# A change to a kernel

A Trainium2 kernel in raw Bass. Each change is traced through the code before it is run; then its result is given, and at the end why.

## The inputs

From the reference program:

~~~python
D_MODEL = 1024
BATCH = 1
SEQ = 1024
DEPTH = 1
DEC_BATCH = 8
DEC_SEQ = 1
PAST_LEN = 4096
PAGE_SIZE = 128
D_MIX = D_MODEL
NSA_WIDTH = D_MIX // 2
SSM_WIDTH = D_MIX - NSA_WIDTH
HEAD_DIM = 64
N_HEADS = NSA_WIDTH // HEAD_DIM
N_KV = 2
GQA = N_HEADS // N_KV
KV_WIDTH = N_KV * HEAD_DIM
N_BRANCH = 3
CMP_BLOCK = 32
SEL_BLOCK = 64
CMP_PER_SEL = SEL_BLOCK // CMP_BLOCK
N_SEL = 16
WINDOW = 512
WIN_QBLOCK = 128
SEL_QCHUNK = 32
SSM_GROUP = 16
N_SSM_GROUPS = SSM_WIDTH // SSM_GROUP
SSM_STATE = 64
N_BUCKETS = 32
MAX_DISTANCE = 128
N_MEM = 256
MEM_HEADS = 4
MEM_HEAD_DIM = 128
MEM_WIDTH = MEM_HEADS * MEM_HEAD_DIM
D_FF = -(-(8 * D_MODEL) // (3 * 256)) * 256
EPS = 1e-6
NEG = -1e30
TINY = 1e-30
FORCE = 1e4
SCALE = HEAD_DIM ** -0.5
MEM_SCALE = MEM_HEAD_DIM ** -0.5
OFF_KVC = NSA_WIDTH
OFF_KVS = OFF_KVC + 2 * KV_WIDTH
OFF_KVW = OFF_KVS + 2 * KV_WIDTH
OFF_GATE = OFF_KVW + 2 * KV_WIDTH
OFF_U = OFF_GATE + N_HEADS * N_BRANCH
IN_COLS = OFF_U + SSM_WIDTH
~~~

The reference program's inputs, by name, type and shape:

~~~text
x_prompt: float32 [1, 1024, 1024]
x_sample: float32 [8, 1, 1024]
cache_kv_cmp: float32 [1, 320, 128, 2, 2, 64]
cache_kv_sel: float32 [1, 320, 128, 2, 2, 64]
cache_kv_win: float32 [1, 8, 512, 2, 2, 64]
state_ssm_re: float32 [1, 8, 32, 64]
state_ssm_im: float32 [1, 8, 32, 64]
cache_mem_kv: float32 [1, 8, 256, 2, 4, 128]
page_table: int32 [8, 32]
mem_prompt: float32 [1, 256, 1024]
w_in: float32 [1, 1024, 1816]
w_out: float32 [1, 1024, 1024]
norm_g: float32 [1, 6, 1024]
grp_norm_g: float32 [1, 1024]
cmp_pos: float32 [1, 2, 32, 64]
cmp_proj: float32 [1, 2, 64, 64]
rel_bias: float32 [32, 8]
ssm_a_re: float32 [1, 32, 64]
ssm_a_im: float32 [1, 32, 64]
ssm_b_re: float32 [1, 32, 64, 16]
ssm_b_im: float32 [1, 32, 64, 16]
ssm_c_re: float32 [1, 32, 16, 64]
ssm_c_im: float32 [1, 32, 16, 64]
ssm_d: float32 [1, 512]
ssm_log_dt: float32 [1, 32]
glu_w: float32 [1, 512, 512]
glu_b: float32 [1, 512]
mem_norm_g: float32 [1, 1024]
xq: float32 [1, 1024, 512]
xkv: float32 [1, 1024, 1024]
xo: float32 [1, 512, 1024]
ffn_wi: float32 [1, 1024, 5632]
ffn_wo: float32 [1, 2816, 1024]
~~~

## The kernel

This version passes the check below. Parts that the changes do not touch are left out, as marked.

~~~python
from contextlib import ExitStack
from math import log, pi
import numpy as np
import concourse.bass as bass
from concourse import mybir
F32 = mybir.dt.float32
F32R = mybir.dt.float32r
I32 = mybir.dt.int32
U32 = mybir.dt.uint32
ALU = mybir.AluOpType
ACT = mybir.ActivationFunctionType
X = mybir.AxisListType.X
P = 128
D = 1024
KD = D // P
T = 1024
NT = T // P
DB = 8
TC = T + DB
# ... lines 20 to 49 left out
XH = 4
NM = 256
EPS = 1e-6
TINY = 1e-30
SC = HD ** -0.5
NEG = -1e30 / SC
FLOOR = -1e20 / SC
XSC = P ** -0.5
# ... lines 58 to 91 left out
TAIL = [("glu", 0), ("gT", 0), ("gT", 1), ("gT", 2)] + [("n0", i) for i in range(4)]
TAIL += [("glu", 1), ("gT", 3)] + [("n0", i) for i in range(4, NT)]
TAIL += [("wT", b) for b in range(DB)] + [("gT", 4), "wS", ("gT", 5), ("glu", 2), "wP", ("gT", 6), "wO", ("gT", 7), ("glu", 3)]
TAIL += [("gT", n) for n in range(8, 2 * DB)]
KV_AT = {4: 1, 8: 2, 13: 3, 18: 5, 22: 6, 26: 7}
# ... lines 97 to 102 stand in the diff
        if i <= NT:
            order.append((f"b{n}", i))
        if i == 1:
            order.append(("rs", n))
        if i >= LAG:
            order.append((f"f{n}", i - LAG))
    return order
def psum_plan():
    order = ["par"] + [("n1", i) for i in range(NT + 1)] + ["C", "h0"]
    order += [("in", m, c) for m in range(4, 6) for c in range(2)]
    order += [("mn", i) for i in range(2)]
    order += [("in", m, c) for m in range(6, 8) for c in range(2)]
    order += [("mk", c) for c in range(8)]
    order += [("SA", 0)]
    for j in range(NPAIR):
        order += ([("SA", j + 1)] if j + 1 < NPAIR else []) + [("SB", j)]
# ... lines 119 to 124 left out
    order += ["ys", "st"] + [("sst", q) for q in range(4)]
    n = len(attention_units())
    for a in range(n + AHEAD + 1):
        if a < n:
            order.append(("SC", a))
        if AHEAD <= a < n + AHEAD:
            order.append(("TR", a - AHEAD))
        if a > AHEAD:
            order.append(("PV", a - AHEAD - 1))
        order += BETWEEN.get(a, [])
    for key in TAIL:
        order += [key + (0,), key + (1,)] if key[0] == "glu" else [key]
    order += ["gS"] + [("ss", c) for c in range(2)] + ["gP", "gO", "oT0", "oT1"]
    order += [("n0", NT)]
    order += [("wo", m, c) for m in range(8) for c in range(2)]
# ... lines 140 to 150 stand in the diff
        if item[0] == "o":
            order += [("wf", item[1], item[2] + n, c) for n in range(2) for c in range(2)]
        else:
            order += [item + (c,) for c in range(2)]
    order += [("b3", i) for i in range(NT + 1)]
    return {k: n for n, k in enumerate(order)}
def hymba_step(nc, x_prompt, x_sample, cache_kv_cmp, cache_kv_sel, cache_kv_win, state_ssm_re, state_ssm_im,
               cache_mem_kv, page_table, mem_prompt, w_in, w_out, norm_g, grp_norm_g, cmp_pos, cmp_proj,
               rel_bias, ssm_a_re, ssm_a_im, ssm_b_re, ssm_b_im, ssm_c_re, ssm_c_im, ssm_d, ssm_log_dt,
               glu_w, glu_b, mem_norm_g, xq, xkv, xo, ffn_wi, ffn_wo,
               y_prompt, y_sample, p_kv_cmp, p_kv_sel, p_kv_win, p_ssm_re, p_ssm_im, p_mem_kv,
               s_kv_cmp, s_kv_sel, s_kv_win, s_ssm_re, s_ssm_im):
    U = psum_plan()
    AT = attention_units()
    ctx = ExitStack()
    with ctx:
        def sb(name, shape, dt=F32):
            return ctx.enter_context(nc.sbuf_tensor(name, shape, dt))
        def sem(name):
            return ctx.enter_context(nc.semaphore(name))
# ... lines 171 to 182 left out
        st = sb("st", [P, 64])
# ... lines 184 to 202 left out
        A = sb("A", [P, 49504])
        def at(first, *shape):
            n = int(np.prod(shape))
            v = A[:, first:first + n]
            if len(shape) == 2:
                v = v.rearrange("p (a b) -> p a b", b=shape[1])
            elif len(shape) == 3:
                v = v.rearrange("p (a b c) -> p a b c", b=shape[1], c=shape[2])
            elif len(shape) == 4:
                v = v.rearrange("p (a b c d) -> p a b c d", b=shape[1], c=shape[2], d=shape[3])
            return v
# ... lines 214 to 231 left out
        NS = 4
# ... lines 233 to 273 left out
        BT = at(18464, NH, T)
# ... lines 275 to 309 left out
        yT = at(37152, KD, TC)
        q2T = at(26720, XH, TC)
        mkv = at(30848, 2, D)
        mkT = at(46432, XH, NM)
        grow = at(45408, D)
        tb = at(45408, 4, D)
        ysum = [None, at(18496, TC), at(45408, TC)]
# ... lines 317 to 330 stand in the diff
        hL = exact("hL", 9216, KD, TC)
        hRaw = exact("hRaw", 9216, KD, TC, dt=F32)
        gH = exact("gH", 26720, FG, TC)
        gL = exact("gL", 26720 + FG * TC, FG, TC)
        gRaw = exact("gRaw", 26720 + FG * TC, FG, TC, dt=F32)
        wRaw = exact("wRaw", 33056, NS, KD * P, dt=F32)
        mAH = exact("mAH", 44896, 4, TC)
        mSH = exact("mSH", 22624, 4, TC)
        mH = [mAH[:, k] for k in range(4)] + [mSH[:, k] for k in range(4)]
        mRaw = [None] + [exact(f"mS{k}", 10208 + k * TC, TC, dt=F32) for k in range(4)]
        mAL = exact("mAL", 14336, 4, TC)
        mL = [mAL[:, k] for k in range(4)] + [exact(f"mSL{k}", 10208 + k * TC, TC) for k in range(4)]
# ... lines 343 to 347 left out
        def slot(key):
            s = U[key] % 4
            return PS[:, 2 * s:2 * s + 2, :].rearrange("p a b -> p (a b)")
        def chunked(key):
            s = U[key] % 4
# ... lines 353 to 358 stand in the diff
        w_loaded = [sem(f"w_loaded{s}") for s in range(NS)]
        consts = sem("consts")
        params = sem("params")
        x_in = [sem(f"x_in{s}") for s in range(NT + 1)]
# ... lines 363 to 373 left out
        y_sum = sem("y_sum")
        mem_stat = sem("mem_stat")
        on_stat = sem("on_stat")
        oF_ready = sem("oF_ready")
# ... lines 378 to 384 stand in the diff
        rt_ready = sem("rt_ready")
        kv_stored = [sem(f"kv_stored{s}") for s in range(2)]
        kv_ready = sem("kv_ready")
        prod_ready = sem("prod_ready")
# ... lines 389 to 426 left out
        grow_in = sem("grow_in")
        res_stat = sem("res_stat")
        res_sum = sem("res_sum")
        res_norm = sem("res_norm")
# ... lines 431 to 438 stand in the diff
        m_lo = sem("m_lo")
        ms_hi = sem("ms_hi")
        ms_lo = sem("ms_lo")
        mt_hi = sem("mt_hi")
# ... lines 443 to 455 left out
        def full(eng, key):
            eng.wait_ge(filled, U[key] + 1)
        def read_out(eng, key):
            eng.wait_ge(emptied[U[key] % 4], U[key] // 4 + 1)
        def free(ins, key):
            ins.then_inc(emptied[U[key] % 4], 1)
        class Own:
            def __init__(self, eng, s):
                self.eng, self.sem, self.n = eng, s, 0
            def step(self, ins):
                ins.then_inc(self.sem, 1)
                self.n += 1
            def settle(self):
                self.eng.wait_ge(self.sem, self.n)
            def then(self, ins):
                self.step(ins)
                self.settle()
        stream = []
        wi_, wo_ = w_in[0], w_out[0]
        def weights_in(m):
            c0 = m * P if m < 4 else OFF_U + (m - 4) * P
            stream.append((wi_[:, c0:c0 + P], KD, ("in", m, 1)))
        for m in range(4, 8):
            weights_in(m)
        for m in range(8):
            stream.append((xkv[0][:, m * P:(m + 1) * P], KD, ("mk", m)))
        first_q = len(stream)
        for m in range(4):
            weights_in(m)
        first_glu = len(stream)
        for m in range(2):
            stream.append((glu_w[0][:, m * P:(m + 1) * P], 4, ("glu", m, 1)))
        for m in range(2, 4):
            stream.append((glu_w[0][:, m * P:(m + 1) * P], 4, ("glu", m, 1)))
        first_wo = len(stream)
        for m in range(8):
# ... lines 492 to 497 stand in the diff
        first_ffn = len(stream)
        for item in ffn:
            if item[0] == "o":
                tiles = group_tiles(item[1])
                src = ffn_wo[0][tiles[0] * P:(tiles[-1] + 1) * P, item[2] * P:(item[2] + 2) * P]
                stream.append((src, len(tiles), None))
            else:
                c0 = item[1] * P + (DFF if item[0] == "u" else 0)
                stream.append((ffn_wi[0][:, c0:c0 + P], KD, None))
# ... lines 507 to 517 left out
        def _(sp):
            for i in range(NT + 1):
                c0, n = token_tile(i)
                src = x_prompt[0, c0:c0 + n, :] if i < NT else x_sample[:, 0, :]
                sp.dma_start(xin[0:n, i, :], src).then_inc(x_in[i], 16)
            def state_parameters():
                with nc.allow_non_contiguous_dma(reason="rows of 16 numbers"):
                    for part, src in enumerate((ssm_b_re, ssm_b_im)):
                        sp.dma_start(braw[:, part], src[0].rearrange("(j a) p i -> (a p) j i", a=2)).then_inc(b_in, 16)
# ... lines 527 to 529 left out
                for part, src in enumerate((state_ssm_re, state_ssm_im)):
                    sp.dma_start(h0row[0:DB, part], src[0].rearrange("b g p -> b (g p)")).then_inc(c_in, 16)
            def past_parameters():
                with nc.allow_non_contiguous_dma(reason="page numbers, one for each compressed block"):
                    for b in range(DB):
                        sp.dma_start(ptc[:, b:b + 1], bass.AP(page_table.tensor, b * NPAGE, [[1, NPAGE], [0, 4], [1, 1]])).then_inc(pt_in, 16)
                sp.dma_start(ptrow[:, :], bass.AP(page_table.tensor, 0, [[NPAGE, DB], [0, NH], [1, NPAGE]])).then_inc(pt_in, 16)
                for n in range(4):
                    for c in range(2):
                        sp.dma_start(posP[32 * n:32 * n + 32, c * P:(c + 1) * P].rearrange("l (g d) -> l g d", g=2),
                                     bass.AP(cmp_pos.tensor, c * CB * HD, [[HD, CB], [0, NKV], [1, HD]])).then_inc(pos_in, 16)
                sp.wait_ge(pblk_zero, 1)
                for c in range(2):
                    for h in range(2):
                        sp.dma_start(pblk[64 * h:64 * h + 64, c, 64 * h:64 * h + 64], cmp_proj[0, c]).then_inc(pos_in, 16)
            for it, (src, kt, _) in enumerate(stream):
                if it == 2:
                    state_parameters()
                    full(sp, ("n1", 1))
                    sp.dma_start(mrow, mem_prompt[0].rearrange("(i p) d -> p i d", p=P)).then_inc(mem_in, 16)
                if it == NS:
                    past_parameters()
                if it == first_q:
# ... lines 553 to 558 stand in the diff
                    sp.wait_ge(rows_saved, 64)
                    for b in range(DB):
                        sp.dma_start(bass.AP(s_kv_win.tensor, b * WIN * 256, [[256, WIN - 1], [1, 256]]),
                                     bass.AP(cache_kv_win.tensor, (b * WIN + 1) * 256, [[256, WIN - 1], [1, 256]])).then_inc(win_stored, 16)
                    sp.dma_start(bass.AP(s_kv_win.tensor, (WIN - 1) * 256, [[WIN * 256, DB], [1, 256]]), win_row).then_inc(win_stored, 16)
                    full(sp, ("SC", len(AT) - 1))
                elif it >= NS and not first_glu < it < first_glu + NS:
                    full(sp, stream[it - NS][2])
                if it == first_glu + 2:
                    sp.wait_ge(win_stored, 16 * (DB + 1))
                    for b in range(DB):
                        rows = s_kv_win[0, b].rearrange("(p r) c g d -> p r c (g d)", r=4)
                        sp.dma_start(wK[:, b], rows[:, :, 0]).then_inc(nbuf_in, 16)
                        sp.dma_start(wV[:, b], rows[:, :, 1]).then_inc(nbuf_in, 16)
                cols_ = src.shape[1]
                ring_slot = wRaw[:, it % NS] if it in split_number else wring[:, it % NS].rearrange("p k n -> p (k n)")
                sp.dma_start(ring_slot[:, 0:kt * cols_]
                             .rearrange("p (k n) -> p k n", n=cols_),
                             src.rearrange("(k p) n -> p k n", p=P)).then_inc(w_loaded[it % NS], 16)
        @block.tensor
        def _(pe):
            item = [0]
            def open_(key):
                if U[key] >= 4:
                    pe.wait_ge(emptied[U[key] % 4], U[key] // 4)
                return slot(key)
            def mm(out, lhsT, rhs, start=True, stop=True):
                return nc.tensor.matmul(out, lhsT=lhsT, rhs=rhs, start=start, stop=stop, skip_group_check=True)
            def tr(out, in_):
                b, n = in_.base_partition(), in_.shape[0]
                return nc.tensor.transpose(out, in_, ident[b:b + n, b:b + n])
# ... lines 590 to 592 left out
            def next_weights():
                it = item[0]
                item[0] += 1
                pe.wait_ge(w_loaded[it % NS], 16 * (it // NS + 1))
# ... lines 597 to 624 left out
            tr(s[:, 128:128 + NPAIR], drow[0:NPAIR]).then_inc(filled, 1)
# ... lines 626 to 684 left out
            for j in range(NPAIR):
# ... lines 686 to 693 left out
                mm(s[:, 528:528 + NC], Tm[j % 2], U2[:, j]).then_inc(filled, 1)
# ... lines 695 to 707 left out
            mm(s[0:32, 32:32 + P], csum[:, 1], pblk[:, 1]).then_inc(filled, 1)
# ... lines 709 to 732 left out
            tr(s[0:32, 0:P], H[:, NC].rearrange("p a j -> p (a j)")).then_inc(filled, 1)
# ... lines 734 to 739 left out
            def compressed_branch(key):
# ... lines 741 to 749 left out
                elif key[0] == "sP":
# ... lines 751 to 754 left out
                    mm(s[:, P:2 * P], summ[:, b, P:2 * P], pblk[:, 1]).then_inc(filled, 1)
# ... lines 756 to 763 left out
                elif key == "sps":
                    pe.wait_ge(pc_ready, 1)
                    s = open_(key)
                    mm(s[0:64, 0:P], same[:, :], Pc[0:64]).then_inc(filled, 1)
                elif key == "scT":
                    s = open_(key)
                    tr(s[:, 0:64], Pc[0:64]).then_inc(filled, 1)
# ... lines 771 to 776 left out
                elif key == "ix1":
                    pe.wait_ge(phys_ready, 1)
                    s = open_(key)
                    tr(s[0:SLOTS, 0:64], phys[0:64, 0:SLOTS]).then_inc(filled, 1)
                elif key == "ix2":
                    read_out(pe, "ix1")
                    s = open_(key)
                    mm(s[0:SL, 0:64], spread[:, :], p15[0:SLOTS]).then_inc(filled, 1)
# ... lines 785 to 955 left out
            def residual(n):
# ... lines 957 to 959 left out
                for i in range(NT + 1 + LAG):
# ... lines 961 to 969 left out
                    if i >= LAG:
# ... lines 971 to 974 left out
                        for k in range(KD):
                            ins = tr(s[:, k * P:k * P + r], tb[0:r, t % 4, k * P:(k + 1) * P])
# ... lines 977 to 986 left out
            for h in range(XH):
                for i in range(2):
                    ins = tr(s[:, (2 * h + i) * P:(2 * h + i + 1) * P], mkv[:, i, h * P:(h + 1) * P])
            ins.then_inc(filled, 1)
# ... lines 991 to 1026 stand in the diff
                    for h in range(XH):
                        ins = mm(s[:, h * NM:(h + 1) * NM], q2T[:, h, i * P:(i + 1) * P], mkT[:, h])
# ... lines 1029 to 1035 stand in the diff
                    ins.then_inc(filled, 1)
                if i >= 3:
                    t = i - 3
                    read_out(pe, ("XT", t))
                    s = open_(("XO", t))
                    for h in range(XH):
                        for c in range(2):
# ... lines 1043 to 1049 stand in the diff
            residual(2)
            pe.wait_ge(h_lo, NT + 1)
            for it, tile in enumerate(ffn):
                pe.wait_ge(w_lo, NWO + it + 1)
                wh, wl = wH[it % 2], wL[it % 2]
# ... lines 1055 to 1083 left out
        def _(pool):
# ... lines 1085 to 1117 left out
            g.tensor_copy(dtrow[0:NPAIR].rearrange("j (a p) -> j a p", a=2),
                          dt2[:, :].unsqueeze(2).to_broadcast([NPAIR, 2, 64])).then_inc(consts, 1)
# ... lines 1120 to 1194 left out
            def gather(n):
                b, gg = n // 2, n % 2
                col = b * 8 + 4 * gg
                pool.indirect_dma_start(out=gring[n % 3][0:SL], out_offset=None, in_=pool_s,
                                        in_offset=bass.IndirectOffsetOnAxis(ap=line[:, col:col + 1], axis=0))\
# ... lines 1200 to 1206 left out
                full(pool, ("gT", n - 3))
                pool.wait_ge(vs_ready, n - 2)
                gather(n)
            full(pool, ("gT", 2 * DB - 1))
            pool.wait_ge(vs_ready, 2 * DB)
# ... lines 1212 to 1227 stand in the diff
                dst = y_prompt[0, i * P:(i + 1) * P] if i < NT else y_sample[:, 0]
                pool.dma_start(dst, x1[0:n, i]).then_inc(stored, 16)
            pool.wait_ge(stored, 16 * (NT + 1))
            pool.wait_ge(mkv_out, 16)
# ... lines 1232 to 1237 left out
        def _(act):
            own = Own(act, act_own)
            a_ = nc.scalar
            def f(out, in_, func=ACT.Copy, **kw):
                return a_.activation(out, in_, func, **kw)
# ... lines 1243 to 1251 left out
            act.dma_start(drow[0:NPAIR].rearrange("j (l c) -> j l c", l=L4),
                          bass.AP(ssm_d.tensor, 0, [[32, NPAIR], [0, L4], [1, 32]])).then_inc(params, 16)
            act.wait_ge(consts, 4)
            def mean_square(i):
# ... lines 1256 to 1258 left out
                f(st[0:n, 16 + i:17 + i], st[0:n, i:i + 1], ACT.Sqrt, scale=1.0 / D, bias=eps_c[0:n]).then_inc(rt_ready, 1)
# ... lines 1260 to 1262 left out
            f(prm[:, 0], cols[:, 104:120], ACT.Exp).then_inc(s5_fun, 1)
            act.wait_ge(s5_arg, 2)
            f(prm[:, 2], prm[:, 1], ACT.Exp).then_inc(s5_fun, 1)
# ... lines 1266 to 1268 left out
            for i in range(2):
                own.then(f(junk2, mrow[:, i], ACT.Square, accum_out=st[:, i:i + 1]))
                f(st[:, 16 + i:17 + i], st[:, i:i + 1], ACT.Sqrt, scale=1.0 / D, bias=eps_c[:, :]).then_inc(mem_stat, 1)
# ... lines 1272 to 1311 left out
            for i in range(NT + 1):
# ... lines 1313 to 1319 left out
                f(kvst[0:n, i % 2, 0:KVC], slot(("kv", i))[0:n, 0:KVC]).then_inc(kv_ready, 1)
# ... lines 1321 to 1346 left out
            act.sem_inc(states_staged, 1)
# ... lines 1348 to 1353 left out
            act.sem_inc(states_staged, 1)
            def softmax_rows(n, src_ready, stat, x, s, scale=SC):
                act.wait_ge(src_ready, n)
                f(x, x, ACT.Exp, bias=st[0:s, 33:34], scale=scale, accum_out=st[0:s, 34:35]).then_inc(stat, 1)
# ... lines 1358 to 1374 left out
            def weights_hi(n):
                item, it = split[n]
                act.wait_ge(w_loaded[it % NS], 16 * (it // NS + 1))
# ... lines 1378 to 1380 left out
                f(parts_at(n)[0][:, 0:size], wRaw[:, it % NS, 0:size]).then_inc(w_hi, 1)
# ... lines 1382 to 1393 left out
            for a in range(n_at + AHEAD + 1):
# ... lines 1395 to 1398 left out
                if a < n_at and br == 0:
                    act.wait_ge(c_raw, i + 1)
                    f(Pm[:, a % NPM, 0:NH * nk], Pm[:, a % NPM, 0:NH * nk], ACT.Exp, scale=SC).then_inc(exp_ready, 1)
                elif a < n_at:
                    r = a % 8 + (40 if br == 2 and i >= 4 else 0)
                    read_out(act, ("SC", a))
                    f(Pm[:, a % NPM, 0:nk], Pm[:, a % NPM, 0:nk], ACT.Exp, bias=st[:, r:r + 1], scale=-1.0,
                      accum_out=st[:, 16 + a % 8:17 + a % 8]).then_inc(exp_ready, 1)
# ... lines 1407 to 1416 left out
            def glu_out(m):
                for c in range(2):
                    key = ("glu", m, c)
                    full(act, key)
                    if c == 0:
                        ins = f(oF[:, m, 0:2 * CH].rearrange("p (a n) -> p a n", a=2), chunked(key), ACT.Sigmoid,
                                bias=cols[:, 64 + m:65 + m])
# ... lines 1424 to 1426 left out
            def output_square(i):
# ... lines 1428 to 1430 left out
                f(st[0:n, c + 1:c + 2], st[0:n, c:c + 1], ACT.Sqrt, scale=1.0 / 512, bias=eps_c[0:n]).then_inc(on_stat, 1)
# ... lines 1432 to 1459 left out
            for c in range(2):
                key = ("ss", c)
                full(act, key)
                if c == 0:
                    ins = f(RS[:, 0:2 * CH].rearrange("p (a n) -> p a n", a=2), chunked(key), ACT.Sqrt,
                            scale=1.0 / 512, bias=eps_c[:, :])
# ... lines 1466 to 1471 left out
            for k in range(4):
                f(mH[k][:, 0:T].rearrange("p (i t) -> p i t", t=P), oNT[:, :, k]).then_inc(m_hi, 1)
# ... lines 1474 to 1486 left out
            f(mAH[:, :, T:TC], oST).then_inc(mt_hi, 1)
# ... lines 1488 to 1491 left out
            def gained_out(stage, n, m):
# ... lines 1493 to 1508 left out
                act.sem_inc(y_sq, 1)
            def residual(n):
# ... lines 1511 to 1522 left out
                free(f(st[0:DB, 16 + NT:17 + NT], slot(("rs", n))[0:DB, NT:NT + 1], ACT.Sqrt, scale=1.0 / D,
                       bias=eps_c[0:DB]), ("rs", n))
                def scaled(i):
# ... lines 1526 to 1529 left out
                    f(tb[0:r, i % 4], x1[0:r, i], scale=st[0:r, 25 + i % 4:26 + i % 4]).then_inc(res_norm, 1)
                for i in range(NT + 1):
# ... lines 1532 to 1534 left out
                    f(st[0:r, 48 + i:49 + i], st[0:r, 32 + i:33 + i], ACT.Sqrt, scale=1.0 / D,
                      bias=eps_c[0:r]).then_inc(res_stat2, 1)
# ... lines 1537 to 1544 left out
            def last_residual():
                full(act, ("wf", NGRP - 1, 7, 1))
                act.dma_start(grow, bass.AP(norm_g.tensor, 5 * D, [[0, P], [1, D]])).then_inc(grow_in, 16)
                for i in range(NT + 1):
                    r = token_tile(i)[1]
                    full(act, ("b3", i))
                    own.then(f(junkR[0:r], slot(("b3", i))[0:r], ACT.Square, accum_out=st[0:r, i:i + 1]))
                    f(st[0:r, 16 + i:17 + i], st[0:r, i:i + 1], ACT.Sqrt, scale=1.0 / D, bias=eps_c[0:r]).then_inc(res_stat, 1)
            residual(1)
            full(act, "mT")
# ... lines 1555 to 1571 stand in the diff
                    for h in range(XH):
# ... lines 1573 to 1584 stand in the diff
            for it, item in enumerate(ffn):
                if it + 1 < FFN_ITEMS:
                    weights_hi(NWO + it + 1)
                n = item[1] % FG
                if item[0] == "g":
# ... lines 1590 to 1593 left out
                    free(f(gRaw[:, n, 2 * CH:TC], chunked(item + (1,))[:, 0], ACT.Silu), item + (1,))
                elif item[0] == "u":
# ... lines 1596 to 1599 left out
        def _(dve):
# ... lines 1601 to 1626 left out
            def normalise(i):
# ... lines 1628 to 1630 left out
                v.tensor_scalar(xin[0:n, i], xin[0:n, i], st[0:n, 32 + i:33 + i], None, ALU.mult).then_inc(xn_ready, 1)
# ... lines 1632 to 1657 left out
            dve.sem_inc(s5_arg, 1)
# ... lines 1659 to 1702 left out
            for i in range(2):
                dve.wait_ge(mem_stat, i + 1)
                own.then(v.reciprocal(st[:, 32 + i:33 + i], st[:, 16 + i:17 + i]))
                v.tensor_scalar(mrow[:, i], mrow[:, i], st[:, 32 + i:33 + i], None, ALU.mult).then_inc(mem_norm, 1)
# ... lines 1707 to 1723 left out
            def states_in(m):
# ... lines 1725 to 1732 left out
                v.tensor_copy(uS[:, m], uTm[:, m % 2, T:TC]).then_inc(uT_ready, 1)
# ... lines 1734 to 1747 left out
            dve.sem_inc(s5_built, 1)
# ... lines 1749 to 1751 left out
            dve.sem_inc(u_moved, 1)
# ... lines 1753 to 1823 left out
            dve.sem_inc(s5_states, 1)
            dve.sem_inc(hs_ready, 1)
# ... lines 1826 to 1851 left out
            dve.sem_inc(y_ready, 1)
            def softmax_in(out, x, bias, release=None):
# ... lines 1854 to 1858 left out
                v.tensor_scalar(st[0:64, 33:34], st[0:64, 32:33], -SC, None, ALU.mult).then_inc(pw_raw, 1)
# ... lines 1860 to 1864 left out
            def weigh_line(n):
# ... lines 1866 to 1869 left out
                tt(r, r, posB.rearrange("p r (c d) -> p (r c) d", c=2).unsqueeze(2)
                   .to_broadcast([P, 2 * ROWS, NKV, HD])).then_inc(weighted, 1)
            def add_line(n):
# ... lines 1873 to 1880 left out
                if k == 3:
                    read_out(dve, key)
                    dve.sem_inc(summ_ready, 1)
            def compressed_branch(key):
# ... lines 1885 to 1891 left out
                elif key == "sps":
# ... lines 1893 to 1915 left out
                    v.tensor_reduce(phys[0:64, 0:SLOTS], onehot[0:64], X, ALU.add).then_inc(phys_ready, 1)
                elif key == "ix2":
# ... lines 1918 to 1920 left out
                    dve.sem_inc(line_ready, 1)
# ... lines 1922 to 1932 left out
            for a in range(n_at + AHEAD + 1):
# ... lines 1934 to 1948 left out
                if a < n_at:
# ... lines 1950 to 1971 left out
                    else:
                        bias = BT[:, h, x0 + k0:x0 + k0 + nk]
                        if br == 2 and i >= 4:
                            own.then(v.tensor_tensor_reduce(out=Pm[:, a % NPM, 0:P], in0=s[:, 0:P], in1=far[:, h],
                                                            scale=-SC, scalar=start, op0=ALU.add, op1=ALU.min,
                                                            accum_out=mx))
                            start, done, bias = mx, P, bias[:, P:]
                        free(v.tensor_tensor_reduce(out=Pm[:, a % NPM, done:nk], in0=s[:, done:nk], in1=bias, scale=-SC,
                                                    scalar=start, op0=ALU.add, op1=ALU.min,
                                                    accum_out=mx if not done else st[:, 40 + r:41 + r]), key)
# ... lines 1982 to 2020 left out
            def output_scale(i):
# ... lines 2022 to 2025 left out
                v.tensor_scalar(src, src, st[0:n, c + 2:c + 3], None, ALU.mult).then_inc(on_ready, 1)
# ... lines 2027 to 2074 left out
            dve.sem_inc(oF_ready, 1)
# ... lines 2076 to 2081 left out
            def weights_lo(n):
                item, it = split[n]
# ... lines 2084 to 2086 left out
                tt(wl[:, 0:size], wRaw[:, it % NS, 0:size], wh[:, 0:size], ALU.subtract).then_inc(w_lo, 1)
# ... lines 2088 to 2120 left out
            tt(mAL[:, :, T:TC], oST, mAH[:, :, T:TC], ALU.subtract).then_inc(m_lo, 1)
# ... lines 2122 to 2133 left out
            def residual(n):
# ... lines 2135 to 2140 left out
                def add(i):
# ... lines 2142 to 2147 left out
                    dve.sem_inc(res_sum, 1)
                def inverse(i):
# ... lines 2150 to 2153 left out
                    v.reciprocal(st[0:r, 25 + i % 4:26 + i % 4], st[0:r, 48 + i:49 + i]).then_inc(res_inv, 1)
# ... lines 2155 to 2175 left out
            def last_residual():
                dve.wait_ge(grow_in, 16)
                for i in range(NT + 1):
# ... lines 2179 to 2181 left out
                    own.then(v.reciprocal(st[0:r, 9 + i % 2:10 + i % 2], st[0:r, 16 + i:17 + i]))
                    if i >= 2:
                        dve.wait_ge(out_ready, i - 1)
                    free(v.scalar_tensor_tensor(dtmp[0:r, i % 2], slot(key)[0:r], st[0:r, 9 + i % 2:10 + i % 2], grow[0:r],
                                                ALU.mult, ALU.mult), key)
                    read_out(dve, key)
                    tt(x1[0:r, i], x1[0:r, i], dtmp[0:r, i % 2], ALU.add).then_inc(out_ready, 1)
            residual(1)
# ... lines 2190 to 2208 stand in the diff
                    full(dve, key)
                    b0 = 4 * (i % 3)
                    own.then(v.tensor_reduce(st[:, 32 + b0:36 + b0], slot(key).rearrange("p (h n) -> p h n", h=XH), X, ALU.max))
                    v.tensor_scalar(st[:, b0:b0 + 4], st[:, 32 + b0:36 + b0], -XSC, None, ALU.mult).then_inc(px_raw, 1)
                if 1 <= i <= NT:
# ... lines 2214 to 2216 left out
                    own.then(v.reciprocal(st[:, 48 + b0:52 + b0], st[:, 16 + b0:20 + b0]))
                    px = Px[:, t % 3].rearrange("p (h n) -> p h n", h=XH)
                    tt(px, px, bcast(st[:, 48 + b0:52 + b0], [P, XH, NM])).then_inc(px_ready, 1)
                if i >= 3:
                    t = i - 3
# ... lines 2222 to 2227 stand in the diff
            weights_lo(NWO)
            for it, item in enumerate(ffn):
                if it + 1 < FFN_ITEMS:
                    weights_lo(NWO + it + 1)
                if item[0] == "u":
                    n = item[1] % FG
                    for c in range(2):
# ... lines 2235 to 2238 left out
                        else:
                            w, s = gRaw[:, n, 2 * CH:TC], chunked(item + (1,))[:, 0]
# ... lines 2241 to 2243 left out
                    dve.sem_inc(g_prod, 1)
# ... lines 2245 to 2283 left out
~~~

## The check

Each version is built for the chip and then run in the instruction-level simulator with its race detector on. The run must end, and the outputs must be finite and agree with the reference within bounds. A version can fail by a data race, a semaphore race, a deadlock, NaN or inf, wrong values, a read of memory that it has not written, or a refusal by the build. The simulator fills memory that was never written with NaN and refuses most reads of bytes that still belong to an earlier tile. The race detector takes semaphore waits and drains, with what follows from them, as order. Queue order serves between TensorE's matmuls and transposes, except in the row-tile case below; on another engine it does not order a compute instruction's write after an earlier compute instruction's read, whatever the distance. It also counts as data races, when nothing orders them, two engines on one PSUM bank and 32-partition quadrant, reads included; two matmuls from different row tiles of one tiling mode into one bank and quadrant; and two Pool instructions in which different Q7 cores both read or both write the same 16 partitions, the cores being counted from each operand's start partition. A wait on an engine's compute instruction covers its earlier compute instructions. Most reads of SBUF or PSUM bytes last written under another tensor's name are refused, padding included.

## Change 1, to the kernel above

~~~diff
--- before.py
+++ after.py
@@ -97,6 +97,8 @@
 def unit_number(i, h, br):
     return i * (2 * NH + 1) + (2 * h + br if br else 0)
 LAG = 3
+SAMPLE_MEM = {0: ["xR"], NT: ["xS"], NT + 2: ["xP", "xO", "xD"]}
+MEM_SUMS = {3: [0], 4: [1], 5: [2, 3], 6: [4, 5], 7: [6, 7]}
 def residual_plan(n):
     order = []
     for i in range(NT + 1 + LAG):
@@ -140,11 +142,11 @@
     order += residual_plan(1)
     order += ["mT"]
     order += [("xq", m, c) for m in range(4) for c in range(2)]
-    order += [("xT", b) for b in range(DB)] + ["xS", "xP", "xO"]
     for i in range(NT + 3):
         order += [("XS", i)] if i < NT else []
         order += [("XT", i - 2)] if 2 <= i < NT + 2 else []
         order += [("XO", i - 3)] if i >= 3 else []
+        order += SAMPLE_MEM.get(i, [])
     order += [("xo", m, c) for m in range(8) for c in range(2)]
     order += residual_plan(2)
     for item in ffn_items():
@@ -317,14 +319,16 @@
         ysq = [None, at(19528, 2, TC), at(46440, 2, TC)]
         Px = at(10272, 3, XH * NM)
         PTx = at(13344, 2, XH * NM)
-        kst = [at(c, 2, 512) for c in (14368, 15392, 10272, 11296, 12320, 13344)]
-        NKB = 6
-        qxz = at(16416, XH, DB, 32)
+        kst = [at(c, 2, 512) for c in (14368, 15392, 16416, 41248, 42272, 43296, 44320, 45408)]
+        qB = at(37152, DB, XH * P)
+        kq = [at(47456, 2, XH, P), at(48480, 2, XH, P)]
+        sMem = at(17760, 2, DB * XH)
+        qrow = at(17824, XH * P)
+        oMem = at(47456, 2 * XH * P)
         mrow = at(0, 2, D)
         memT = at(2048, KD, NM)
         mkv_new = at(8224, 2, D)
         Vm = at(18464, DB, 2, 512)
-        kTm = at(37152, DB, XH, NM)
         Pxs = at(17440, NM)
         PTxs = at(17440 + 256, 2, 32)
         hH = exact("hH", 18464, KD, TC)
@@ -353,6 +357,7 @@
             return PS[:, 2 * s:2 * s + 2, 0:CH]
         bias_dram = nc.dram_tensor("bias_by_distance", [NH, VL], F32, kind="Internal").ap()
         win_row = nc.dram_tensor("new_window_row", [DB, 256], F32, kind="Internal").ap()
+        q_row = nc.dram_tensor("sample_memory_queries", [DB, XH * P], F32, kind="Internal").ap()
         sel_row = nc.dram_tensor("new_selected_row", [DB, 256], F32, kind="Internal").ap()
         filled = sem("filled")
         emptied = [sem(f"emptied{s}") for s in range(4)]
@@ -378,7 +383,6 @@
         mkv_out = sem("mkv_out")
         mkv_in = sem("mkv_in")
         weighted = sem("weighted")
-        qxz_zero = sem("qxz_zero")
         b_in = sem("b_in")
         c_in = sem("c_in")
         xn_ready = sem("xn_ready")
@@ -431,8 +435,15 @@
         mem_in = sem("mem_in")
         mem_norm = sem("mem_norm")
         vm_in = sem("vm_in")
-        kst_in = [sem(f"kst_in{s}") for s in range(NKB)]
-        qxz_ready = sem("qxz_ready")
+        kst_in = [sem(f"kst_in{s}") for s in range(DB)]
+        qrow_ready = sem("qrow_ready")
+        qrow_out = sem("qrow_out")
+        qB_in = sem("qB_in")
+        kq_ready = sem("kq_ready")
+        kq_summed = sem("kq_summed")
+        sx_raw = sem("sx_raw")
+        sx_ready = sem("sx_ready")
+        oMem_ready = sem("oMem_ready")
         px_raw = sem("px_raw")
         px_ready = sem("px_ready")
         m_hi = sem("m_hi")
@@ -492,6 +503,7 @@
             stream.append((wo_[:, m * P:(m + 1) * P], KD, ("wo", m, 1)))
         for m in range(4):
             stream.append((xq[0][:, m * P:(m + 1) * P], KD, ("xq", m, 1)))
+        first_xo = len(stream)
         for m in range(8):
             stream.append((xo[0][:, m * P:(m + 1) * P], 4, ("xo", m, 1)))
         ffn = ffn_items()
@@ -553,6 +565,12 @@
                     sp.wait_ge(s5_built, 1)
                     sp.wait_ge(u_moved, 1)
                     sp.dma_start(wkv, wi_[:, NH * HD:OFF_U].rearrange("(k p) n -> p k n", p=P)).then_inc(wkv_in, 16)
+                if it == first_xo + NS:
+                    sp.wait_ge(qrow_ready, 1)
+                    sp.dma_start(q_row, qrow[0:DB]).then_inc(qrow_out, 16)
+                    sp.wait_ge(qrow_out, 16)
+                    sp.dma_start(qB.rearrange("p b c -> p (b c)"),
+                                 bass.AP(q_row.tensor, 0, [[0, P], [1, DB * XH * P]])).then_inc(qB_in, 16)
                 if it - NS in split_number:
                     sp.wait_ge(w_lo, split_number[it - NS] + 1)
                 elif it == first_glu:
@@ -991,36 +1009,45 @@
             for i in range(NT - 3, NT + 1):
                 read_out(pe, ("f1", i))
             dense("xq", range(4), [KD], lambda k: hT[:, k])
-            for b in range(DB):
-                pe.wait_ge(kst_in[b % NKB], 16 * (b // NKB + 1))
-                s = open_(("xT", b))
-                for h in range(XH):
+            def sample_memory(key):
+                if key == "xR":
+                    for m in range(XH):
+                        read_out(pe, ("xq", m, 1))
+                    s = open_(key)
+                    for h in range(XH):
+                        ins = tr(s[0:DB, h * P:(h + 1) * P], q2T[:, h, T:TC])
+                    ins.then_inc(filled, 1)
+                elif key == "xS":
+                    pe.wait_ge(kq_summed, DB)
+                    s = open_(key)
                     for i in range(2):
-                        ins = tr(s[:, (2 * h + i) * P:(2 * h + i + 1) * P], kst[b % NKB][:, i, h * P:(h + 1) * P])
-                ins.then_inc(filled, 1)
-            for b in range(DB - 4, DB):
-                read_out(pe, ("xT", b))
-            pe.wait_ge(qxz_ready, 1)
-            s = open_("xS")
-            for b in range(DB):
-                for h in range(XH):
-                    ins = mm(s[0:32, 0:NM], qxz[:, h, b], kTm[:, b, h], b + h == 0, b + h == DB + XH - 2)
-            ins.then_inc(filled, 1)
-            pe.wait_ge(px_ready, 1)
-            s = open_("xP")
-            for i in range(2):
-                ins = tr(s[:, i * 32:(i + 1) * 32], Pxs[0:32, i * P:(i + 1) * P])
-            ins.then_inc(filled, 1)
-            read_out(pe, "xP")
-            pe.wait_ge(vm_in, 16 * DB)
-            s = open_("xO")
-            for b in range(DB):
-                for h in range(XH):
+                        ins = tr(s[0:32, i * P:(i + 1) * P], sMem[:, i])
+                    ins.then_inc(filled, 1)
+                elif key == "xP":
+                    pe.wait_ge(sx_ready, 1)
+                    s = open_(key)
                     for i in range(2):
-                        ins = mm(s[:, h * DB + b:h * DB + b + 1], Vm[:, b, i, h * P:(h + 1) * P],
-                                 PTxs[:, i, b * XH + h:b * XH + h + 1], i == 0, i == 1)
-            ins.then_inc(filled, 1)
+                        ins = tr(s[:, i * 32:(i + 1) * 32], Pxs[0:32, i * P:(i + 1) * P])
+                    ins.then_inc(filled, 1)
+                elif key == "xO":
+                    read_out(pe, "xP")
+                    pe.wait_ge(vm_in, 16 * DB)
+                    s = open_(key)
+                    for a in range(2):
+                        for i in range(2):
+                            for j in range(4):
+                                ins = mm(s[32 * j:32 * j + 32, a * 512:(a + 1) * 512], PTxs[:, i], Vm[:, 4 * a + j, i],
+                                         i == 0, i == 1)
+                    ins.then_inc(filled, 1)
+                elif key == "xD":
+                    pe.wait_ge(oMem_ready, 1)
+                    s = open_(key)
+                    for n in range(2 * XH):
+                        ins = tr(s[:, n * P:(n + 1) * P], oMem[:, n * P:(n + 1) * P])
+                    ins.then_inc(filled, 1)
             read_out(pe, "mT")
+            for m in range(XH):
+                read_out(pe, ("xq", m, 0))
             for i in range(NT + 3):
                 if i < NT:
                     s = open_(("XS", i))
@@ -1029,7 +1056,7 @@
                     ins.then_inc(filled, 1)
                 if 2 <= i < NT + 2:
                     t = i - 2
-                    pe.wait_ge(px_ready, t + 2)
+                    pe.wait_ge(px_ready, t + 1)
                     s = open_(("XT", t))
                     for c in range(8):
                         ins = tr(s[:, c * P:(c + 1) * P], Px[:, t % 3, c * P:(c + 1) * P])
@@ -1043,7 +1070,9 @@
                             ins = mm(s[:, h * P:(h + 1) * P], mkv[:, c, 512 + h * P:512 + (h + 1) * P],
                                      PTx[:, t % 2, (2 * h + c) * P:(2 * h + c + 1) * P], c == 0, c == 1)
                     ins.then_inc(filled, 1)
-            read_out(pe, "xO")
+                for key in SAMPLE_MEM.get(i, []):
+                    sample_memory(key)
+            read_out(pe, "xD")
             for i in range(NT - 2, NT):
                 read_out(pe, ("XO", i))
             dense("xo", range(8), [4], lambda k: q2T[:, k])
@@ -1212,16 +1241,24 @@
             pool.wait_ge(mkv_out, 16)
             pool.dma_start(mkv, p_mem_kv[0, 0].rearrange("(i p) c h d -> p i (c h d)", p=P)).then_inc(mkv_in, 16)
             full(pool, ("wo", 7, 1))
-            g.memset(qxz, 0.0).then_inc(qxz_zero, 1)
             for b in range(DB):
-                if b >= NKB:
-                    full(pool, ("xT", b - NKB))
+                if b == 3:
+                    full(pool, ("b1", NT))
+                if b == 7:
+                    full(pool, ("f1", NT))
                 kv = cache_mem_kv[0, b].rearrange("(i p) c h d -> p i c (h d)", p=P)
-                pool.dma_start(kst[b % NKB], kv[:, :, 0]).then_inc(kst_in[b % NKB], 16)
+                pool.dma_start(kst[b], kv[:, :, 0]).then_inc(kst_in[b], 16)
             full(pool, ("xq", XH - 1, 1))
             for b in range(DB):
                 kv = cache_mem_kv[0, b].rearrange("(i p) c h d -> p i c (h d)", p=P)
                 pool.dma_start(Vm[:, b], kv[:, :, 1]).then_inc(vm_in, 16)
+            pool.wait_ge(qB_in, 16)
+            for b in range(DB):
+                pool.wait_ge(kst_in[b], 16)
+                if b >= 2:
+                    pool.wait_ge(kq_summed, b - 1)
+                g.tensor_tensor(kq[b % 2].rearrange("p i h d -> p i (h d)"), kst[b],
+                                qB[:, b].unsqueeze(1).to_broadcast([P, 2, XH * P]), ALU.mult).then_inc(kq_ready, 1)
             for i in range(NT + 1):
                 n = token_tile(i)[1]
                 pool.wait_ge(out_ready, i + 1)
@@ -1555,17 +1592,27 @@
             free(f(mkT.rearrange("p h n -> p (h n)"), slot("mT")), "mT")
             for m in range(4):
                 dense_out("xq", m, q2T[:, m])
-            for b in range(DB):
-                full(act, ("xT", b))
-                free(f(kTm[:, b].rearrange("p h n -> p (h n)"), slot(("xT", b))), ("xT", b))
-            act.wait_ge(px_raw, 1)
-            free(f(Pxs[0:32], slot("xS")[0:32, 0:NM], ACT.Exp, bias=st[0:32, 33:34], scale=XSC,
-                   accum_out=st[0:32, 34:35]), "xS")
-            full(act, "xP")
-            free(f(PTxs.rearrange("p a c -> p (a c)"), slot("xP")[:, 0:64]), "xP")
-            for i in range(NT + 2):
+            def sample_memory(key):
+                if key == "xR":
+                    full(act, key)
+                    f(qrow[0:DB], slot(key)[0:DB, 0:XH * P]).then_inc(qrow_ready, 1)
+                    act.wait_ge(qrow_ready, 1)
+                    act.sem_inc(emptied[U[key] % 4], 1)
+                elif key == "xS":
+                    act.wait_ge(sx_raw, 1)
+                    free(f(Pxs[0:32], slot(key)[0:32, 0:NM], ACT.Exp, bias=st[0:32, 45:46], scale=XSC,
+                           accum_out=st[0:32, 46:47]), key)
+                elif key == "xP":
+                    full(act, key)
+                    free(f(PTxs.rearrange("p a c -> p (a c)"), slot(key)[:, 0:64]), key)
+                elif key == "xO":
+                    full(act, key)
+                    f(oMem, slot(key)).then_inc(oMem_ready, 1)
+                    act.wait_ge(oMem_ready, 1)
+                    act.sem_inc(emptied[U[key] % 4], 1)
+            for i in range(NT + 3):
                 if i < NT:
-                    act.wait_ge(px_raw, i + 2)
+                    act.wait_ge(px_raw, i + 1)
                     if i >= 3:
                         full(act, ("XT", i - 3))
                     b0 = 4 * (i % 3)
@@ -1573,12 +1620,14 @@
                         ins = f(Px[:, i % 3, h * NM:(h + 1) * NM], slot(("XS", i))[:, h * NM:(h + 1) * NM], ACT.Exp,
                                 bias=st[:, b0 + h:b0 + h + 1], scale=XSC, accum_out=st[:, 16 + b0 + h:17 + b0 + h])
                         free(ins, ("XS", i)) if h == XH - 1 else own.step(ins)
-                if i >= 2:
+                if 2 <= i < NT + 2:
                     t = i - 2
                     full(act, ("XT", t))
                     if t >= 2:
                         full(act, ("XO", t - 2))
                     free(f(PTx[:, t % 2], slot(("XT", t))), ("XT", t))
+                for key in SAMPLE_MEM.get(i, []):
+                    sample_memory(key)
             residual(2)
             act.wait_ge(mkv_out, 16)
             weights_hi(NWO)
@@ -2190,19 +2239,22 @@
             for m in range(4):
                 for c in range(2):
                     read_out(dve, ("xq", m, c))
-            dve.wait_ge(qxz_zero, 1)
-            for h in range(XH):
-                own.step(v.tensor_copy(qxz[:, h].rearrange("p b c -> p (b c)")[:, h::36], q2T[:, h, T:TC]))
-            own.settle()
-            dve.sem_inc(qxz_ready, 1)
-            full(dve, "xS")
-            own.then(v.tensor_reduce(st[0:32, 32:33], slot("xS")[0:32, 0:NM], X, ALU.max))
-            v.tensor_scalar(st[0:32, 33:34], st[0:32, 32:33], -XSC, None, ALU.mult).then_inc(px_raw, 1)
-            read_out(dve, "xS")
-            own.then(v.reciprocal(st[0:32, 36:37], st[0:32, 34:35]))
-            v.tensor_scalar(Pxs[0:32], Pxs[0:32], st[0:32, 36:37], None, ALU.mult).then_inc(px_ready, 1)
-            full(dve, "xO")
-            free(v.tensor_copy(q2T[:, :, T:TC], slot("xO")[:, 0:32].rearrange("p (h b) -> p h b", h=XH)), "xO")
+            def sample_memory(key):
+                if key == "xS":
+                    full(dve, key)
+                    own.then(v.tensor_reduce(st[0:32, 44:45], slot(key)[0:32, 0:NM], X, ALU.max))
+                    v.tensor_scalar(st[0:32, 45:46], st[0:32, 44:45], -XSC, None, ALU.mult).then_inc(sx_raw, 1)
+                elif key == "xP":
+                    read_out(dve, "xS")
+                    own.then(v.reciprocal(st[0:32, 47:48], st[0:32, 46:47]))
+                    v.tensor_scalar(Pxs[0:32], Pxs[0:32], st[0:32, 47:48], None, ALU.mult).then_inc(sx_ready, 1)
+                elif key == "xD":
+                    full(dve, key)
+                    for a in range(2):
+                        for h in range(XH):
+                            c = a * (XH * P + 4 * XH) + h * (P + 1)
+                            ins = v.tensor_copy(q2T[:, h, T + 4 * a:T + 4 * a + 4], slot(key)[:, c:c + 109:36])
+                            free(ins, key) if a and h == XH - 1 else own.step(ins)
             for i in range(NT + 3):
                 if i < NT:
                     key = ("XS", i)
@@ -2222,6 +2274,11 @@
                     key = ("XO", t)
                     full(dve, key)
                     free(v.tensor_copy(q2T[:, :, t * P:(t + 1) * P], slot(key)[:, 0:512].rearrange("p (h n) -> p h n", h=XH)), key)
+                for b in MEM_SUMS.get(i, []):
+                    dve.wait_ge(kq_ready, b + 1)
+                    v.tensor_reduce(sMem[:, :, XH * b:XH * (b + 1)], kq[b % 2], X, ALU.add).then_inc(kq_summed, 1)
+                for key in SAMPLE_MEM.get(i, []):
+                    sample_memory(key)
             for m in range(1, 8):
                 add_squares(2, m)
             residual(2)
~~~

### Trace

1. The diff, in order.
- Plans: `SAMPLE_MEM`, `MEM_SUMS`. The eight `xT` keys go; `xR` (i=0), `xS` (i=8), and `xP`, `xO`, `xD` (i=10) join the XS/XT/XO loop.
- Buffers in `A`: eight `kst` of 1024 columns, `qB`, `kq[2]`, `sMem`, `qrow`, `oMem`. `qxz` and `kTm` go; `Px` and `PTx` stay.
- DRAM `q_row`; semaphores `qrow_ready`, `qrow_out`, `qB_in`, `kq_ready`, `kq_summed`, `sx_raw`, `sx_ready`, `oMem_ready`, eight `kst_in`.
- SP: `qrow` out and broadcast back at `it == first_xo + NS`.
- PE: new `sample_memory`; `px_ready` threshold becomes t+1; `xq` c=0 waits before XS 0.
- Pool: memset gone, new waits at b=3 and b=7, eight products.
- ACT: xR, xS, xP, xO inside the loop; `px_raw` threshold i+1.
- DVE: sums, softmax in st 44..47, xD copy.

2. PSUM order. Keys run xq(3,0), xq(3,1), XS0, xR, XS1, XS2, XT0, XS3, XT1, XO0. PE issues them in the same order, so `filled` matches `U`. At the tail: XT5, XO4, XT6, XO5, xS, XT7, XO6, XO7, xP, xO, xD. xS reuses XT5's slot, xP reuses xS's, xO reuses XT7's, xD reuses XO6's. Each has exactly one emptying increment: `free`, or `sem_inc` after a wait on the reader's semaphore.

3. Do the thresholds agree? Sample stages now use `sx_raw` and `sx_ready`, so `px_raw` gets one per i and `px_ready` one per t. ACT's `i + 1` and PE's `t + 1` are right.

4. Can the memory chain deadlock? SP reaches `first_xo + 4` after waiting for xq(3,1). It then needs `qrow_ready`, which comes at ACT i=0 from xR; that needs only XS0 and the xq reads. Pool needs b1, f1, xq and `qB_in`. DVE first waits for `kq_ready` at i=3. Product b waits for `kq_summed >= b-1`: b=2 needs 1, b=7 needs 6. PE's xS needs 8, which DVE reaches at i=7, before its own i=8. No cycle appears.

5. Is xO indexed correctly? For b=4a+j the wanted row is 32j + 4b + h = 36j + 16a + h, in column block 4a+h. After xD that is column 128(4a+h) + 36j + 16a + h = 528a + 129h + 36j. The code has `c = a * (XH * P + 4 * XH) + h * (P + 1)` and `c:c + 109:36`, giving 0, 36, 72, 108. It agrees. The interleaved groups in one bank sit in different quadrants; the Trainium skill's page on PSUM says zero regions go by bank and quadrant, so the `start` flags do not disturb one another. Each output is 512 fp32, one bank.

6. Operands. Pool's `tensor_tensor` has [P,2,512] SBUF operands only, all from partition 0. The reduction goes [P,2,4,128] to [P,2,4] in fp32. Both are legal shapes. st 44..47 lies outside 32..43 and 48..59, which the loop uses.

7. Space for late buffers. `qB` is 37152..41248 and kst[3..6] 41248..45344, inside `yT` (37152..45408). kst[3] waits for `full(pool, ("b1", NT))`, behind the printed transposes of residual 1. The lines that read `yT` there are left out. kst[7] is 45408..46432, the first slot of `tb`, and waits for f1 NT. `kq` is 47456..49504, clear of `mkT` (46432..47456), and ends exactly at the size of `A`. `oMem` reuses kq[0] only after xO, which follows `kq_summed` 8. These hold.

8. Space for early buffers. kst[0] is 14368..15392, kst[1] 15392..16416, kst[2] 16416..17440. `Px = at(10272, 3, XH * NM)` is 10272..13344. `PTx = at(13344, 2, XH * NM)` is 13344..15392, with `PTx[:, 0]` at 13344..14368 and `PTx[:, 1]` at 14368..15392. The second half is exactly kst[0]. Is kst[0] consumed before ACT writes `PTx[:, 1]`?

9. The reader is Pool's product 0, `g.tensor_tensor(kq[0]..., kst[0], qB[:, 0]...)`, after `qB_in` and `kst_in[0]`. Its completion shows only in `kq_ready` = 1. The sole waiter is DVE in `MEM_SUMS` at i=3, `dve.wait_ge(kq_ready, b + 1)`, placed after the XS, normalising and XO parts of that trip.

10. The writer is ACT at i=3, t=1: `free(f(PTx[:, t % 2], slot(("XT", t))), ("XT", t))`. Its waits are:
- `px_raw >= 4`, from DVE's XS3 part, which precedes the `kq_ready` wait of that trip;
- `full(XT, 0)` and `full(XT, 1)`. PE's XT1 needs `px_ready >= 2`, from DVE i=2, and the slot of XS1, freed by ACT. PE's XS3 needs a slot freed earlier.

None of these carries `kq_ready`. The unseen DVE lines belong to the unchanged code and cannot name the new semaphore.

11. Does another chain close it? ACT's xR at i=0 precedes the product, so it orders nothing after it. `kq_summed` is awaited only by Pool, and by PE at i=8. The removed code had ACT empty every `xT` before the loop, which ordered all `kst` reads before `PTx`; that protection went with the hunk. So the read of kst[0] and the write of `PTx[:, 1]` are unordered. The kst[0] DMA write and the ACT write are unordered too, since only Pool waits on `kst_in[0]`.

12. Practical timing points the same way: the product needs two dependent DMAs, each with about 2 µs fixed cost by the Trainium skill's DMA page, the second filling 2 MiB. ACT can reach i=3 first, and then the scores of sample 0 would use probabilities as keys. The values stay finite, so the order fault comes before any NaN.

13. kst[1] and kst[2] lie above 15392, so `PTx` leaves them alone; hL at 9216..17472 is written only in residual 2, after xD. No other overlap shows.

14. Weighing: slots, counts, indexing and the wait cycles hold. The overlap of kst[0] with `PTx[:, 1]` has no ordering wait on any schedule, and the race detector should report it as Pool's read against ACT's write. Wrong values are only a possible consequence and rank below it. The forecast is a data race in SBUF.

Verdict before the run: it fails with a data race (chance of passing: 4 in 100).

### Result

The version failed with a data race.

~~~text
RaceCondition: Single-core race (core 0)
WRITE(A) without proper synchronization with prior op WRITE(A) that updates kst_in0 to 16, but this WRITE only waited on kst_in0 >= 0. The prior op is SDMA packets on SWDGE queue 0 (qPoolDynamic) engines 0,1,2,3,4,5,6,7,8,9,10,11,12,13,14,15 (#112 on engine 0).
Prior Instruction I-12205 :  PL DMACopy wait:S[filled]>=639 out=[dt.float32@A_set+14368:[[49504, 128], [512, 2], [1, 512]]] in=[dt.float32@in_cache_mem_kv_set:[[1024, 128], [131072, 2], [1, 512]]] queue=qPoolDynamic mode=Copy oob_is_err=True cce_op=AluOpType.bypass single_packet=False ant_dge_precooked=False  update:S[kst_in0]+=16
Current Instruction I-13824 : ACT Activation wait:S[filled]>=674 out=[dt.float32@A_set+14368:[[49504, 128], [1, 1024]]] in=[dt.float32@PS_set+1024:[[4096, 128], [1, 1024]], 0, 1, 0] func=ActivationFunctionType.Copy  update:S[emptied1]++1
~~~

## Trying a fix

Steps 8 to 11 found this: I-13824 is ACT's t = 1 write of `PTx[:, 1]` at 14368, I-12205 Pool's load of `kst[0]` there. The message shows step 11's write pair. ACT needs `kq_ready >= 1`, which also implies `kst_in[0]` at 16.

~~~diff
--- before.py
+++ after.py
@@ -1626,4 +1626,6 @@
                     if t >= 2:
                         full(act, ("XO", t - 2))
+                    if t == 1:
+                        act.wait_ge(kq_ready, 1)
                     free(f(PTx[:, t % 2], slot(("XT", t))), ("XT", t))
                 for key in SAMPLE_MEM.get(i, []):
~~~

Product 0 follows Pool's wait on `kst_in[0]`, so its increment orders both the load and the read before ACT's write. The new wait adds little deadlock risk: the product needs `qrow_ready` from ACT's i = 0 and no `kq_summed`, and DVE waits for the same count at i = 3. Later odd t stay covered. The main risk is a second race in `yT` or `tb` space, whose left-out lines cannot be checked. Chance of passing: 83 in 100.

The patched version passed the check.

The pass confirms that the new wait puts both the fill and the read of `kst[0]` ahead of ACT's write, without a deadlock; the patched version was not run on a chip. It cures the fault and keeps the whole change. It gives up ACT's freedom to empty XT 1 before product 0 is done. PE could instead wait for `kq_ready` before XT 1's transposes, which would hold back more work.

## Why change 1 failed

The deciding rule, from the check and the code, is that two engines' accesses to the same bytes, one of them a write, must be ordered, here by a chain of semaphore waits. Before the change PE waited on `kst_in` ahead of each `xT` transpose, and ACT's loop emptied all eight before its first `PTx` write.

A chip is exposed too: no wait holds ACT until Pool's product 0 has read `kst[0]`, so sample 0 could be scored against probabilities. The damage itself was not run.

The trace in hindsight. Steps 8 to 11 decided it, and they hold.

Step 14 is false in "should report it as Pool's read against ACT's write". The message names the DMA write against ACT's write, the pair that step 11 added second. The Pool read is unordered by the same reasoning, but no message shows it.

Step 7 says too much in "behind the printed transposes of residual 1". The printed transposes from `tb` are the `f1` stage, and with `LAG = 3` the plan puts `("b1", NT)` before `("f1", 5)` to `("f1", 8)`.

Step 13 is false in "No other overlap shows". `mAL` is 14336..18464 and covers `kst[0]` to `kst[2]` as well. Their loads wait for `full(pool, ("wo", 7, 1))`, and the check found no fault there.

No second fault was named. The patched version's pass supports, in the simulator, the slot, deadlock and indexing steps. Step 10 partly rested on left-out DVE lines; the message bears out its conclusion.

To carry over. When a change removes a stage whose waits ran before a loop, recompute which staging buffers alias the loop's buffers, and find for each a wait chain from both the DMA fill and its new last reader to the loop's first write of the bytes that they share.
